# A change to a kernel

A Trainium2 kernel in Tile for eight cores. Each change is traced through the code before it is run; then its result is given, and at the end why.

## The inputs

From the reference program:

~~~python
D_MODEL = 2048
BATCH = 1
SEQ = 256
DEPTH = 1
GRID_W = 64
CTX_LEN = 256
N_HEADS_ATTN = 16
HEAD_DIM = 64
D_ATTN = N_HEADS_ATTN * HEAD_DIM
D_MIX = D_MODEL
D_CONV = D_MIX - D_ATTN
N_CONV_GROUPS = 16
CONV_WIDTH = 3
WIN_H = 8
WIN_W = 16
ROW_BLOCK = 2
D_FF = 5632
ROPE_BASE = 10000.0
EPS = 1e-6
N_MOD = 9
SPLITS = (D_ATTN, 2 * D_ATTN, 3 * D_ATTN, 3 * D_ATTN + D_CONV, 3 * D_ATTN + 2 * D_CONV)
D_IN = 3 * D_ATTN + 3 * D_CONV
kernel_name = "hybrid_na_shortconv_macaron_dit_layer"
_drawn_inputs = setup_float32
def setup_float32(seed: int = 0) -> dict:
    key = jax.random.key(0)
    ks = jax.random.split(key, 24)
    f32 = jnp.float32
    L, D = DEPTH, D_MODEL
    def nrm(k, shape, s):
        return jax.random.normal(k, shape, f32) * s
    def gain(k, shape):
        return 1.0 + 0.05 * jax.random.normal(k, shape, f32)
    return {
        "x": nrm(ks[0], (BATCH, SEQ, D), 1.0),
        "c": nrm(ks[1], (BATCH, D), 1.0),
        "ctx": nrm(ks[2], (BATCH, CTX_LEN, D), 1.0),
        "c_ctx": nrm(ks[3], (D,), 1.0),
        "w_ada": nrm(ks[4], (L, D, N_MOD * D), 0.5 * D ** -0.5),
        "b_ada": nrm(ks[5], (L, N_MOD * D), 0.02),
        "ff1_norm": gain(ks[6], (L, D)),
        "ff1_w_in": nrm(ks[7], (L, D, 2 * D_FF), D ** -0.5),
        "ff1_w_out": nrm(ks[8], (L, D_FF, D), D_FF ** -0.5),
        "mix_norm": gain(ks[9], (L, D)),
        "w_in": nrm(ks[10], (L, D, D_IN), D ** -0.5),
        "q_norm": gain(ks[11], (L, HEAD_DIM)),
        "k_norm": gain(ks[12], (L, HEAD_DIM)),
        "rpb": nrm(ks[13], (L, N_HEADS_ATTN, 2 * WIN_H - 1, 2 * WIN_W - 1), 0.1),
        "conv_w": nrm(ks[14], (L, CONV_WIDTH, D_CONV), CONV_WIDTH ** -0.5),
        "conv_b": nrm(ks[15], (L, D_CONV), 0.02),
        "out_norm_attn": gain(ks[16], (L, D_ATTN)),
        "out_norm_conv": gain(ks[17], (L, D_CONV)),
        "w_out": nrm(ks[18], (L, D_MIX, D), D_MIX ** -0.5),
        "ff2_norm": gain(ks[19], (L, D)),
        "ff2_w_in": nrm(ks[20], (L, D, 2 * D_FF), D ** -0.5),
        "ff2_w_out": nrm(ks[21], (L, D_FF, D), D_FF ** -0.5),
    }
def setup_float32(seed=0):
    import zlib
    import numpy as np
    out = dict(_drawn_inputs(seed))
    spreads = {}
    factors = {'ff1_norm': 7.116,
     'mix_norm': 2.911,
     'q_norm': 8.0,
     'k_norm': 8.0,
     'rpb': 40.716,
     'conv_b': 64.0,
     'out_norm_attn': 25.79,
     'out_norm_conv': 25.75,
     'ff2_norm': 8.0}
    for name, (base, spread) in spreads.items():
        noise = np.random.default_rng([zlib.crc32(name.encode()), seed]).standard_normal(out[name].shape)
        drawn = base * np.exp(spread * noise) if base else spread * noise
        out[name] = __import__('jax').numpy.asarray(drawn.astype(out[name].dtype))
    for name, factor in factors.items():
        out[name] = (out[name] * factor).astype(out[name].dtype)
    return out
def setup_inputs():
    return {k: jnp.asarray(v).astype(jnp.bfloat16) for k, v in setup_float32(0).items()}
~~~

## The kernel

This version passes the check below. Parts that the changes do not touch are left out, as marked.

~~~python
import numpy as np
import ml_dtypes
import concourse.bass as bass
import concourse.tile as tile
from concourse import mybir
BF = mybir.dt.bfloat16
F32 = mybir.dt.float32
F16 = mybir.dt.float16
HS = 2.0 ** -6
ALU = mybir.AluOpType
ACT = mybir.ActivationFunctionType
AX = mybir.AxisListType
GROUPS = [list(range(8))]
D = 2048
EPS = 1e-6
_ALL = ("core_a", "core_b", "hbm")
def input_shard_spec():
    return {
        "ff1_norm": (None, _ALL),
        "mix_norm": (None, _ALL),
        "ff2_norm": (None, _ALL),
        "rpb": (None, _ALL, None, None),
        "conv_w": (None, None, _ALL),
        "conv_b": (None, _ALL),
        "out_norm_attn": (None, _ALL),
        "out_norm_conv": (None, _ALL),
        "ff1_w_out": (None, _ALL, None),
    }
def _tables():
# ... lines 30 to 35 left out
    rope = np.stack([np.tile(cs.T, (2, 1)), np.tile(sn.T, (2, 1))], 1).astype(np.float32)
# ... lines 37 to 41 left out
    mask = np.tile(m, (2, 4))[::-1]
# ... lines 43 to 49 left out
def kernel(tc, ins, outs):
# ... lines 51 to 55 left out
    SYNC = mybir.DependencyInfo(mybir.DependencyClass.Sync, mybir.DependencyReason.DATA)
    ET = mybir.EngineType
# ... lines 58 to 63 left out
    ):
        def T(shape, dt=F32, name=None, tag=None, pool=ap, **kw):
            return pool.tile(shape, dt, name=name, tag=tag or name, **kw)
        nbank = [0]
        rot = list(range(8))
        def PS(shape, dt=F32, bank=None):
            b = rot[nbank[0] % len(rot)] if bank is None else bank
            nbank[0] += bank is None
            return pp.tile(shape, dt, name=f"bank{b}", tag=f"bank{b}")
        hist = []
        DEPTH = [4]
        def bulk(out, in_, depth=None, after=None):
            depth = depth or DEPTH[0]
            i = nc.sync.dma_start(out=out, in_=in_)
            if len(hist) >= depth:
                tc.add_manual_dep(i.ins, hist[-depth].ins.name, SYNC, reason="throttle")
            if after is not None:
                tc.add_manual_dep(i.ins, after.ins.name, SYNC, reason="throttle")
            hist.append(i)
            return i
# ... lines 84 to 102 left out
        ADA_SLOT = {1: "wq0", 0: "wq1", 4: "wm0", 3: "wm1", 2: "wm2", 5: "ada", 7: ("ffin9", "ffin11", "ffin13", "ffin15"), 6: ("ffin8", "ffin10", "ffin12", "ffin14"), 8: "ada"}
        def load_ada(j, after=None):
            if isinstance(ADA_SLOT[j], tuple):
                ada_sb[j] = [wp.tile([128, 4, 256], BF, name=f"ada{j}_{q}", tag=t) for q, t in enumerate(ADA_SLOT[j])]
                for q, t in enumerate(ada_sb[j]):
                    bulk(t[:], wada[:, q * 4:(q + 1) * 4, bass.ds(pid * 256 + j * 2048, 256)])
                return
            t = wp.tile([128, 16, 256], BF, name=f"ada{j}", tag=ADA_SLOT[j])
            for hf in range(2):
                bulk(t[:, hf * 8:(hf + 1) * 8, :], wada[:, hf * 8:(hf + 1) * 8, bass.ds(pid * 256 + j * 2048, 256)], after=after)
                after = None
            ada_sb[j] = t
# ... lines 115 to 118 left out
        def load_brow(j, tag):
            brow[j] = T([1, 256], BF, f"brow{j}", tag=tag)
            return nc.sync.dma_start(out=brow[j][:], in_=ins["b_ada"][:, bass.ds(pid * 256 + j * 2048, 256)])
# ... lines 122 to 126 left out
        eyf = T([128, 128], F32, "eyf", pool=cp)
        w1v = ins["ff1_w_in"][0].rearrange("(k p) (s c) -> p k s c", p=128, s=2)
        w2v = ins["ff2_w_in"][0].rearrange("(k p) (s c) -> p k s c", p=128, s=2)
        def load_ffin(v, nm, ks, ts, after=None):
            for k in ks:
                t = wp.tile([128, 2, 704], BF, name=f"{nm}{k}", tag=f"ffin{k}")
                bulk(t[:], v[:, k, :, bass.ds(pid * 704, 704)], after=after)
                after = None
                ts[k] = t
        w1 = {}
        load_ffin(w1v, "w1_", range(3), w1)
        w1o = [wp.tile([128, 2, 2048], BF, name=f"w1o{i}", tag=f"wq{i}") for i in (2,)]
# ... lines 139 to 149 left out
        def ars(dst, src, scale, nm):
            nc.scalar.activation(dst, src, ACT.Abs_reciprocal_sqrt, bias=eps[nm][:], scale=scale)
# ... lines 152 to 171 left out
        def norm_a(i, t, nm):
            ss = T([128, 1], F32, f"{nm}ss{i}")
            junk = T([128, 2048], BF, f"junk{nm}{i}", tag="snd0")
            nc.scalar.activation(junk[:], t[:], ACT.Square, accum_out=ss[:])
            rs = T([128, 1], F32, f"{nm}rs{i}")
            if nm == "x":
                ars(rs[:], ss[:], 1.0 / D, "o")
            else:
                rsqrt(rs[:], ss[:], 1.0 / D, EPS, [128, 1], f"{nm}{i}")
            nc.vector.tensor_scalar(t[:].bitcast(F16), t[:], rs[:], None, ALU.mult)
        def norm_b(xT, i, t):
            t16 = t[:].bitcast(F16)
            for g in range(2):
                ps = PS([128, 8, 128], F16)
                for k in range(8):
                    kk = g * 8 + k
                    nc.tensor.transpose(ps[:, k, :], t16[:, kk * 128:(kk + 1) * 128], ident16[:])
                (nc.vector.tensor_copy if g else nc.scalar.copy)((xT[g][:, :, i * 128:(i + 1) * 128] if isinstance(xT, list) else xT[:, g * 8:(g + 1) * 8, i * 128:(i + 1) * 128]), ps[:])
# ... lines 190 to 205 left out
        def ada_mm(j, bank=None, hs=(0, 1), ps=None):
            ps = PS([128, 2, 2], F32, bank) if ps is None else ps
            for h in hs:
                for k in range(16):
                    nc.tensor.matmul(ps[:, h, :], lhsT=ada_sb[j][:, k, h * 128:(h + 1) * 128], rhs=csv[:, k, :], start=(k == 0), stop=(k == 15))
            return ps
        class AdaVec:
            def __init__(self, j, tags, nv=1):
                self.j, self.k, self.n = j, 0, nv
                self.acc = [T([128, 256], F32, f"acc{a}{j}", tag=tags[a]) for a in range(2)]
                self.out = [T([128, 256], F16, f"accx{a}") for a in range(2)]
            def step(self, n):
                for i in range(self.k, self.k + n):
                    k, v, a = (i, 0, i % 2) if self.n == 1 else (i // 2, i % 2, i % 2)
                    w = ada_sb[self.j]
                    w = w[k // 4][:, k % 4, :] if isinstance(w, list) else w[:, k, :]
                    c = csf[:, k, v:v + 1]
                    dst = self.out[a] if i >= 16 * self.n - 2 else self.acc[a]
                    if i < 2:
                        nc.vector.tensor_scalar(dst[:], w, c, None, ALU.mult)
                    else:
                        nc.vector.scalar_tensor_tensor(dst[:], w, c, self.acc[a][:], ALU.mult, ALU.add)
                self.k += n
            def cols(self, bank=None, ps=None):
                ps = PS([128, 2, 2], F32, bank) if ps is None else ps
                sets = [self.out] if self.n == 1 else [[o] for o in self.out]
                c = 3 - len(sets)
                for h in range(2):
                    for v, outs in enumerate(sets):
                        for a, o in enumerate(outs):
                            nc.tensor.matmul(ps[:, h, v:v + c], lhsT=o[:, h * 128:(h + 1) * 128], rhs=ones[:, 0:c], start=(a == 0), stop=(a == len(outs) - 1))
                return ps
            def row(self, *a, **kw):
                return sum_row(self.j, [o[:] for o in self.out], *a, **kw)
        def sum_row(j, outs, name, dt, mul, tag=None, bank=None):
            ps = PS([128, 256], F32, bank)
            for a, o in enumerate(outs):
                nc.tensor.matmul(ps[:], lhsT=ones[:], rhs=o, start=(a == 0), stop=False)
            nc.tensor.matmul(ps[:], lhsT=ones[0:1, :], rhs=brow[j][:], start=False, stop=True)
            o = T([128, 256], dt, name, tag=tag)
            nc.scalar.activation(o[:], ps[:], ACT.Copy, scale=mul)
            return o
        class AdaProd(AdaVec):
            def __init__(self, j, tags, nv=1, pool=ap, outs=("tb1", "rbc")):
                self.j, self.k, self.n, self.sums = j, 0, nv, []
                self.m = 32 // len(tags) // 2
                self.pr = [T([128, self.m, 256], F16, f"pr{j}{a}", tag=t, pool=pool) for a, t in enumerate(tags)]
                self.out = [T([128, 256], F16, f"accy{a}", tag=outs[a]) for a in range(nv)]
            def step(self, n):
                for i in range(self.k, self.k + n):
                    (v, k), m = divmod(i, 16), self.m
                    w = ada_sb[self.j]
                    w = w[k // 4][:, k % 4, :] if isinstance(w, list) else w[:, k, :]
                    nc.scalar.activation(self.pr[k // m][:, k % m, :], w, ACT.Copy, scale=csf[:, k, v:v + 1])
                    if k % m == m - 1:
                        self.sums += [(v, k // m, h) for h in (4, 2, 1) if 2 * h <= m] + ([(v, k // m, 0)] if k >= m else [])
                self.k += n
            def add(self, n=1):
                for _ in range(min(n, len(self.sums))):
                    v, q, h = self.sums.pop(0)
                    p, o = self.pr[q], self.out[v]
                    if h == 0:
                        nc.vector.tensor_tensor(o[:], o[:], p[:, 0, :], ALU.add)
                    elif h == 1:
                        nc.vector.tensor_tensor(p[:, 0, :] if q else o[:], p[:, 0, :], p[:, 1, :], ALU.add)
                    else:
                        nc.vector.tensor_tensor(p[:, 0:h, :], p[:, 0:h, :], p[:, h:2 * h, :], ALU.add)
        def bias2(j, b=None):
            src = (pt[:, 12:30] if b is None else b[:]).rearrange("p (c j) -> p j c", c=2)[:, j]
            return src.unsqueeze(2).to_broadcast([128, 2, 2])
        def ada_scale(j, grow, dst, mul=1.0, bank=None, ps=None):
            ps = ada_mm(j, bank) if ps is None else ps
            t = T([128, 2, 2], F32, f"adat{j}")
            nc.vector.tensor_tensor(t[:], ps if isinstance(ps, bass.AP) else ps[:], bias2(j, pb1), ALU.add)
            g = pt[:, grow:grow + 2].unsqueeze(2).to_broadcast([128, 2, 2])
            if mul != 1.0:
                nc.vector.scalar_tensor_tensor(dst, t[:], float(mul), g, ALU.mult, ALU.mult)
            else:
                nc.vector.tensor_tensor(dst, t[:], g, ALU.mult)
        def ada_shift(j, dst, bank=None):
            ps = ada_mm(j, bank)
            return nc.vector.tensor_tensor(dst, ps[:], bias2(j), ALU.add)
        def ada_gate(j, dst, mul):
            ps = ada_mm(j)
            nc.vector.tensor_tensor(dst, ps[:], bias2(j), ALU.add)
            if mul != 1.0:
                nc.vector.tensor_scalar(dst, dst, mul, None, ALU.mult)
        def ag(out, in_, pat, stream=None, extra=()):
            pairs = [(out, in_, pat)] + list(extra)
            with tc.collective(replica_groups=GROUPS, shared_outs=[o for o, _, _ in pairs], sems=1, stream=stream) as cc:
                (recv,) = cc.sems
                n = 0
                for o, i, p in pairs:
                    n += cc.remote_dma_broadcast_einops(o, i, remote_sem=recv, repeat=p, sizes={"a": 4, "p": 16} if "(a p)" in p else None)
                cc.wait_inc(recv, n, acquire=[o for o, _, _ in pairs])
        def ag2(out, in_, out2, in2, mid=None):
            with tc.collective(replica_groups=GROUPS, shared_outs=[out, out2], sems=2) as cc:
                r0, r1 = cc.sems
                n0 = cc.remote_dma_broadcast_einops(out, in_, remote_sem=r0, repeat="R p f -> S p R f")
                if mid:
                    mid()
                n1 = cc.remote_dma_broadcast_einops(out2, in2, remote_sem=r1, repeat="R p f -> S p R f")
                cc.wait_inc(r0, n0, acquire=[out])
                cc.wait_inc(r1, n1, acquire=[out2])
        def a2a(out, in_, stream=None):
            with tc.collective(replica_groups=GROUPS, shared_outs=[out], sems=1, stream=stream) as cc:
                (recv,) = cc.sems
                n = cc.remote_dma_broadcast_einops(out, in_, remote_sem=recv, rearrange="R p S f -> S p R f")
                cc.wait_inc(recv, n, acquire=[out])
        def keep_warm(n, src=None, bank=None):
            ps = PS([128, 512], F32, bank)
            for _ in range(n):
                nc.tensor.matmul(ps[:], lhsT=ident, rhs=xt[0][:, 0:512].bitcast(F16) if src is None else src, start=True, stop=True)
# ... lines 319 to 326 left out
        def modulate_k(dst, src, mods, k, v):
            g, b = mods[:, k // 2, k % 2, v:v + 1], mods[:, k // 2, k % 2, 2 + v:3 + v]
            if k % 2:
                return nc.scalar.activation(dst, src, ACT.Identity, bias=b, scale=g)
            return nc.vector.tensor_scalar(dst, src, g, b, ALU.mult, ALU.add)
        def lhs_in(w, k, f):
            c = f * 128 if f < 5 else (768 + (f - 5) * 128 if f < 10 else 640)
            return w[k][:].rearrange("p s c -> p (s c)")[:, c:c + 128]
# ... lines 335 to 339 left out
        def silu_to(src, n, nm, p=128):
            t = T([128, n], F32, nm, tag={"s5x": "s50", "s5c": "s51"}.get(nm, nm))
            nc.scalar.activation(t[:p], src, ACT.Silu)
            return t
        def swiglu(dst, s, lo, hi):
            nc.vector.scalar_tensor_tensor(dst[0:64], lo, HS, s[0:64], ALU.mult, ALU.mult)
            if hi is not None:
                nc.vector.scalar_tensor_tensor(dst[64:128], hi, HS, s[64:128], ALU.mult, ALU.mult)
# ... lines 348 to 360 left out
        tc.add_manual_dep(i.ins, hist[-1].ins.name, SYNC, reason="throttle")
# ... lines 362 to 382 left out
        w1o = [wp.tile([128, 2, 2048], BF, name=f"w1o{i}", tag=f"wq{i}") for i in range(2)] + w1o
# ... lines 384 to 386 left out
        wo = wp.tile([128, 16, 256], BF, name="wo", tag="wo")
        wov = ins["w_out"][0].rearrange("(k p) c -> p k c", p=128)
        wmix = [wp.tile([128, 16, 2, 128], BF, name=f"wmix{i}", tag=f"wm{i}") for i in range(3)]
# ... lines 390 to 393 left out
        def load_mix(i, pieces=range(8), after=None):
            for p in pieces:
                k, s = p % 4 * 4, p // 4
                bulk(wmix[i][:, k:k + 4, s, :], wmv[:, k:k + 4, 2 * i + s, bass.ds(pid * 128, 128)], after=after)
                after = None
# ... lines 399 to 428 left out
            def __init__(self, w, h, n, nm):
                self.w, self.h, self.n, self.nm = w, h, n, nm
                ps = PS([128, n], F32)
                for k in range(16):
                    nc.tensor.matmul(ps[:], lhsT=lhs_in(w, k, 10), rhs=h(k), start=(k == 0), stop=(k == 15))
                self.prev = ps[64:128, :]
                self.s5 = silu_to(ps[0:64, :], n, f"s5{nm}", 64)
            def pair(self, i, dst, dst5):
                n = self.n
                ps = PS([128, 2, n], F32)
                for s in range(2):
                    for k in range(16):
                        nc.tensor.matmul(ps[:, s, :], lhsT=lhs_in(self.w, k, 5 * s + i), rhs=self.h(k), start=(k == 0), stop=(k == 15))
                s = silu_to(ps[:, 0, :], n, f"sil{i % 2}")
                swiglu(dst, s, self.prev, ps[0:64, 1, :])
                self.prev = ps[64:128, 1, :]
                if i == 4:
                    swiglu(dst5, self.s5, self.prev, None)
# ... lines 447 to 461 left out
        def mods_done():
            nc.vector.tensor_scalar(gate1[:], a2.cols()[:], 0.5 / HS, None, ALU.mult)
            nc.vector.scalar_tensor_tensor(gate1[:], bias2(2), 0.5 / HS, gate1[:], ALU.mult, ALU.add)
            nc.vector.tensor_tensor(s2[:], a3.cols()[:], bias2(3), ALU.add)
            shx.shift(s2[:, :, 0])
            shc.shift(s2[:, :, 1])
# ... lines 468 to 478 left out
        EV, OD = range(0, 16, 2), (range(1, 12, 2), range(13, 16, 2))
        class FF2In:
            def __init__(self, w, h, n, nm):
                self.w, self.h, self.n, self.nm = w, h, n, nm
                self.ps0 = PS([128, n + 1], F32)
            def first(self, ks):
                for k in ks:
                    nc.tensor.matmul(self.ps0[:], lhsT=lhs_in(self.w, k, 10), rhs=self.h(k)[:, 0:self.n + 1], start=(k == 0), stop=(k == 15), skip_group_check=True)
            def begin(self, rb):
                n, self.rb, ps = self.n, rb, self.ps0
                bi = T([128, 1], F32, f"ffb5{self.nm}")
                nc.scalar.copy(bi[:], ps[:, n:n + 1])
                t = T([128, n], F32, f"fft5{self.nm}", tag="cgs")
                nc.vector.tensor_tensor(t[:], ps[:, 0:n], rb, ALU.mult)
                self.prev = (t[64:128], bi[64:128])
                self.s5 = T([128, n], F32, f"s5{self.nm}", tag=f"s5{self.nm[-1]}")
                nc.scalar.activation(self.s5[0:64], t[0:64], ACT.Silu, bias=bi[0:64], scale=1.0)
            def pair(self, i, ks, ps=None):
                n = self.n
                ps = PS([128, 2, n + 1], F32) if ps is None else ps
                for s in range(2):
                    for k in ks:
                        nc.tensor.matmul(ps[:, s, :], lhsT=lhs_in(self.w, k, 5 * s + i), rhs=self.h(k)[:, 0:n + 1], start=(k == 0 and s == 0), stop=(k == 15), skip_group_check=True)
                return ps
# ... lines 503 to 515 left out
        def shard_T(src, nm):
            o = T([128, 2, 256], F32, nm)
            ps = PS([128, 2, 256], BF)
            for h in range(2):
                for t in range(2):
                    nc.tensor.transpose(ps[:, h, t * 128:(t + 1) * 128], src[:, t, h * 128:(h + 1) * 128], ident)
            nc.scalar.copy(o[:], ps[:])
            return o
        perm16 = T([128, 128], F16, "perm16", pool=cp)
        nc.vector.tensor_copy(perm16[:], cbf[:, 384:512])
        qg = T([128, 2], F32, "qg")
# ... lines 527 to 530 left out
        cgb = T([128, 2], F32, "cgb")
        nc.vector.tensor_scalar(cgb[:, 0:1], pt[:, 7:8], 1.0 / HS, None, ALU.mult)
        nc.vector.tensor_tensor(cgb[:, 1:2], pt[:, 7:8], pt[:, 11:12], ALU.mult)
        ars(warm[:], ones[:, 0:1], 1.0, "o")
# ... lines 535 to 540 left out
        def ff1_out_part(hid, half, snd, Ss):
            for S in Ss:
                d = S * 2 + half
                ps = PS([128, 256], F32)
                for k in range(6):
                    nc.tensor.matmul(ps[:], lhsT=w1o[k // 2][:, k % 2, d * 128:(d + 1) * 128], rhs=hid[:, k, :], start=(k == 0), stop=(k == 5))
                i = (nc.vector.tensor_copy if S % 2 else nc.scalar.copy)(snd[:, S, :], ps[:])
            return i
        def resid(dst, rcv, base, gate, fill=()):
            fill = list(fill) + [lambda: None] * 3
            nc.vector.tensor_tensor(rcv[:, 0:4, :], rcv[:, 0:4, :], rcv[:, 4:8, :], ALU.add)
            fill[0]()
            nc.vector.tensor_tensor(rcv[:, 0:2, :], rcv[:, 0:2, :], rcv[:, 2:4, :], ALU.add)
            fill[1]()
            nc.vector.tensor_tensor(rcv[:, 0, :], rcv[:, 0, :], rcv[:, 1, :], ALU.add)
            nc.vector.scalar_tensor_tensor(dst, rcv[:, 0, :], gate, base, ALU.mult, ALU.add)
        def stats_col(dst, srcs, n, bank=None, copy=None):
            m = n // 128
            ps = PS([128, m], F32, bank)
            for t in range(m):
                for i, q in enumerate(srcs):
                    nc.tensor.matmul(ps[:, t:t + 1], lhsT=q[:, t * 128:(t + 1) * 128], rhs=ones[:, 0:1], start=(i == 0), stop=(i == len(srcs) - 1))
            return (copy or nc.vector.tensor_copy)(dst, ps[:])
        def rstd_cols(r8, m, nm):
            r = T([128, m], F32, f"rc{nm}")
            nc.vector.tensor_reduce(r[:], r8.rearrange("p r m -> p m r"), AX.X, ALU.add)
            rsqrt(r[:], r[:], HS * HS / D, HS * HS * EPS, [128, m], f"c{nm}")
            return r
        def diags(r, m, first=0):
            dg = [T([128, 128], F32, f"dg{first + j}") for j in range(m)]
            for j in range(m):
                nc.vector.tensor_scalar(dg[j][:], eyf[:], r[:, j:j + 1], None, ALU.mult)
            return dg
        def bcast_diags(dst, dg, bank=None):
            ps = PS([128, len(dg), 128], F32, bank)
            for j, d in enumerate(dg):
                nc.tensor.matmul(ps[:, j, :], lhsT=onesf[:], rhs=d[:], start=True, stop=True)
            nc.scalar.copy(dst, ps[:])
        def bcast_cols(dst, r, m, nm):
            bcast_diags(dst, diags(r, m))
        FT = {"x": "xnT", "f0": "tok0", "f1": "tok1"}
        class Share:
            def __init__(self, n, nm):
                self.n, self.nm, self.m = n, nm, n // 128
                self.xb = T([128, 2, n + 2], F16, f"xb{nm}")
                self.sq = T([128, 2, n], BF, f"sq{nm}", tag="hsqq" if nm == "f1" else "sq")
                if nm == "c":
                    self.hf = [T([128, 8, n + 2], F16, f"full{nm}{h}", tag=("cnTa", "cnTb")[h]) for h in range(2)]
                    self.h = lambda k: self.hf[k % 2][:, k // 2, :]
                else:
                    self.full = T([128, 8, 2, n + 2], F16, f"full{nm}", tag=FT[nm])
                    self.h = lambda k: self.full[:, k // 2, k % 2, :]
                self.bufs()
            def shift(self, sh):
                nc.vector.tensor_copy(self.xb[:, :, self.n:self.n + 2], sh.unsqueeze(2).to_broadcast([128, 2, 2]))
            def half(self, h, x1, gm):
                i = nc.vector.tensor_scalar(self.xb[:, h, 0:self.n], x1, gm, None, ALU.mult)
                nc.scalar.activation(self.sq[:, h, :], x1, ACT.Square)
                return i
            def bufs(self):
                self.r8 = T([128, 8, self.m], F32, f"r8{self.nm}")
                self.col = T([128, self.m], F32, f"col{self.nm}")
            def stats(self, copy=None, bank=None):
                return stats_col(self.col[:], [self.sq[:, 0, :], self.sq[:, 1, :]], self.n, bank, copy=copy)
            def ap(self, h=None):
                if h is None:
                    return self.full[:].rearrange("p r h f -> p r (h f)"), self.xb[:].rearrange("p h f -> p (h f)")
                return self.hf[h][:], self.xb[:, h, :]
            def rstd(self):
                return rstd_cols(self.r8[:], self.m, self.nm)
        for qt in range(2):
            nc.vector.tensor_tensor(bias[:, qt], bias[:, qt], mask.unsqueeze(1).to_broadcast([128, 2, 256]), ALU.add)
        GA = "R p f -> S p R f"
        A2 = "R p S f -> S p R f"
        x1 = xTs
        x1c = cTs
        shx = Share(256, "x")
        shc = Share(256, "c")
        rx = [T([128, 8, 256], F16, f"rcvx{h}", tag=f"rcv{h}") for h in range(2)]
        rc = [T([128, 8, 256], F16, f"rcvc{h}", tag=f"tok{h}") for h in range(2)]
        cx = tc.collective(replica_groups=GROUPS, sems=9,
                           shared_outs=[t[:] for t in rx + rc] + [shx.full[:], shx.r8[:], shc.hf[0][:], shc.hf[1][:], shc.r8[:]])
        cc = cx.__enter__()
        sm = cc.sems
        LO, HI = range(4), range(4, 8)
        last = [None]
        def send(hid, half, rcv, sem, mid={}):
            snd = T([128, 8, 256], F16, f"snd{half}")
            for S in range(8):
                last[0] = ff1_out_part(hid, half, snd, range(S, S + 1))
                if S in mid:
                    mid[S]()
            return cc.remote_dma_broadcast_einops(rcv[half][:], snd[:], remote_sem=sem, rearrange=A2)
        grow = []
        def row5():
            return sum_row(5, [p5[:, a, :] for a in range(2)], "grow", F16, 1.0)
        a7 = AdaVec(7, ("ta0", "tb0"))
        a6 = AdaProd(6, ("ffin1", "ffin3", "ffin5", "ffin7"), pool=wp, outs=("yc",))
        def a67(n7, n6, d=0):
            a7.step(n7)
            a6.step(n6)
            a6.add(d)
        n = send(hidx, 0, rx, sm[0], {0: mods_done, 3: lambda: a67(1, 0), 4: lambda: a67(1, 0), 5: lambda: a67(1, 1), 6: lambda: a67(1, 1), 7: lambda: a67(1, 1)})
        cc.wait_inc(sm[0], n, acquire=[rx[0][:]])
        n = send(hidx, 1, rx, sm[1], {S: lambda: a67(1, 1) for S in range(8)})
        resid(x1[:, 0, :], rx[0], xTs[:, 0, :], gate1[:, 0, 0:1])
        shx.half(0, x1[:, 0, :], g2[:, 0, 0:1])
        cc.wait_inc(sm[1], n, acquire=[rx[1][:]])
        def x_res():
            resid(x1[:, 1, :], rx[1], xTs[:, 1, :], gate1[:, 1, 0:1])
            shx.half(1, x1[:, 1, :], g2[:, 1, 0:1])
            o, i = shx.ap()
            return cc.remote_dma_broadcast_einops(o, i, remote_sem=sm[2], repeat=GA)
        nx = []
        g3 = T([128, 2, 2], F32, "g3")
        s3 = T([128, 2, 2], F32, "s3")
        nc0 = send(hidc, 0, rc, sm[4], {0: lambda: a67(1, 1), 1: lambda: a67(1, 1), 2: lambda: (a67(1, 1), grow.append(row5())),
                                        3: lambda: nx.append(x_res()), 4: lambda: a67(0, 1), 5: lambda: a67(0, 1), 6: lambda: a67(0, 0, 3), 7: lambda: a67(0, 0, 3)})
        load_mix(1, range(3, 6), after=last[0])
# ... lines 660 to 666 left out
        for S in range(1, 8):
            snd_last = ff1_out_part(hidc, 1, snd, range(S, S + 1))
            if S < 4:
                a6.add(2)
        nc1 = cc.remote_dma_broadcast_einops(rc[1][:], snd[:], remote_sem=sm[5], rearrange=A2)
        cc.wait_inc(sm[4], nc0, acquire=[rc[0][:]])
        def core_sum(r8, m, nm):
            r = T([128, m], F32, f"cs{nm}")
            last[0] = nc.vector.tensor_reduce(r[:], r8.rearrange("p r m -> p m r"), AX.X, ALU.add)
            return r
        rcx = core_sum(shx.r8[:], 2, "x")
        load_mix(1, range(6, 8), after=last[0])
        ars(rcx[:], rcx[:], HS * HS / D, "d")
        qT = T([128, 256], F16, "qT")
        kT = T([128, 512], F16, "kT")
        vv = T([128, 4, 128], BF, "vv")
        rbx = T([128, 256], F32, "rbx")
        def proj(s, h, ks=range(16), ps=None, bank=None):
            ks, ks0 = list(ks), 0
            ps = PS([128, 257], F32, bank) if ps is None else ps
            for k in ks:
                assert k == 0 or ps is not None
                nc.tensor.matmul(ps[:], lhsT=wmix[s // 2][:, k, s % 2, :], rhs=h(k)[:, 0:257], start=(k == ks0), stop=(k == 15))
            return ps
        def scaled(ps, rb, nm, tag):
            b = T([128, 1], F32, f"b{nm}")
            if nm == "c1":
                nc.vector.tensor_scalar(b[:], ps[:, 256:257], HS, None, ALU.mult)
            else:
                nc.vector.tensor_copy(b[:], ps[:, 256:257])
            t = T([128, 256], F32, f"t{nm}", tag=tag)
            nc.vector.tensor_tensor(t[:], ps[:, 0:256], rb, ALU.mult)
            return t, b
        def head_a(ps, rb, j, nm, tag, dt):
            t, b = scaled(ps, rb, nm, tag)
            sq = T([128, 256], BF, f"hsq{nm}")
            nc.scalar.activation(sq[:], t[:], ACT.Square, bias=b[:], scale=1.0)
            g = T([128, 256], dt, f"hg{nm}")
            nc.vector.tensor_scalar(g[:], t[:], b[:], qg[:, j:j + 1], ALU.add, ALU.mult)
            return g, sq
        def head_ss(sq, bank):
            ps = PS([128, 256], F32, bank)
            nc.tensor.matmul(ps[:], lhsT=blk, rhs=sq[:], start=True, stop=True)
            return ps
        def head_sqrt(ps, nm, tag):
            r = T([128, 256], F32, f"hr{nm}", tag=tag)
            ars(r[:], ps[:], 1.0, "h")
            return r
        def head_rot_mm(g, bank):
            ps = PS([128, 256], F32, bank)
            nc.tensor.matmul(ps[:], lhsT=perm16[:], rhs=g[:], start=True, stop=True)
            return ps
        def rot_a(g, ta):
            t1 = T([128, 256], F16, "rot1", tag=ta)
            nc.vector.tensor_tensor(t1[:], g[:], rope[:, 0, :], ALU.mult)
            return t1
        def rot_b(pr, tb):
            t2 = T([128, 256], F16, "rot2", tag=tb)
            nc.vector.tensor_tensor(t2[:], pr[:], rope[:, 1, :], ALU.mult)
            return t2
        def v_T(ps, rb, nm, tag, t0):
# ... lines 728 to 733 left out
            def fin(bank):
                pv = PS([128, 2, 128], BF, bank)
                for tt in range(2):
                    nc.tensor.transpose(pv[:, tt, :], vb[:, tt * 128:(tt + 1) * 128], ident)
                return lambda: nc.scalar.copy(vv[:, t0:t0 + 2, :], pv[:])
            return fin
        BB = [rot[(nbank[0] + i) % 8] for i in range(8)]
        conv1 = proj(4, hmx, bank=BB[0])
        dgx = [T([128, 128], F32, f"dg{j}") for j in range(2)]
        def dgj(j):
            return lambda: nc.vector.tensor_scalar(dgx[j][:], eyf[:], rcx[:, j:j + 1], None, ALU.mult)
        resid(x1c[:, 0, :], rc[0], cTs[:, 0, :], gate1[:, 0, 1:2], [dgj(0), dgj(1)])
        i = shc.half(0, x1c[:, 0, :], g2[:, 0, 1:2])
# ... lines 747 to 749 left out
        cc.wait_inc(sm[5], nc1, acquire=[rc[1][:]])
        conv2 = proj(5, hmx, range(8), bank=BB[1])
        bcast_diags(rbx[:].rearrange("p (a b) -> p a b", a=2), dgx, BB[2])
        proj(5, hmx, range(8, 16), conv2)
        resid(x1c[:, 1, :], rc[1], cTs[:, 1, :], gate1[:, 1, 1:2])
        i = shc.half(1, x1c[:, 1, :], g2[:, 1, 1:2])
        load_ffin(w2v, "w2_", range(2, 16, 2), w2, after=i)
        o, i = shc.ap(1)
        nh1 = cc.remote_dma_broadcast_einops(o, i, remote_sem=sm[7], repeat=GA)
        qp = proj(0, hmx, range(12), bank=BB[3])
        here = shc.stats(nc.scalar.copy, BB[2])
        proj(0, hmx, range(12, 16), qp)
        n2 = cc.remote_dma_broadcast_einops(shc.r8[:], shc.col[:], remote_sem=sm[8], repeat=GA)
        cc.wait_inc(sm[6], nh0, acquire=[shc.hf[0][:]])
# ... lines 764 to 768 left out
        ada8 = ada_sb[8] = wp.tile([128, 16, 256], BF, name="ada8", tag=ADA_SLOT[8])
        def load_ada8(hf, after=None):
            bulk(ada8[:, hf * 8:(hf + 1) * 8, :], wada[:, hf * 8:(hf + 1) * 8, bass.ds(pid * 256 + 8 * 2048, 256)], after=after)
        load_ada8(0)
        w2l = wp.tile([128, 4, 256], BF, name="w2l", tag="w2l")
        w2ov = ins["ff2_w_out"][0].rearrange("(r f) c -> f r c", r=8)
        hmc = shc.h
        cvf = [T([128, 8, 128], BF, f"cvf{t}", tag=("snd0", "cTs")[t]) for t in range(2)]
        cvs = [T([128, 128], BF, f"cvs{t}") for t in range(2)]
        c8 = T([128, 8, 2], F32, "c8")
        ccol = T([128, 2], F32, "ccol")
        csq = T([128, 256], BF, "csq")
        af = [T([128, 8, 128], BF, f"af{qt}", tag=f"rcv{qt}") for qt in range(2)]
        a8 = [T([128, 8, 1], F32, f"a8{qt}") for qt in range(2)]
        acol = [T([128, 1], F32, f"acol{qt}") for qt in range(2)]
        ff0 = [T([128, 8, 130], F16, f"fullf0{h}", tag=("tok0", "snd1")[h]) for h in range(2)]
        xb0 = [T([128, 130], F16, f"xbf0{h}") for h in range(2)]
        ff1 = T([128, 8, 2, 130], F16, "fullf1", tag="tok1")
        xb1 = T([128, 2, 130], F16, "xbf1")
        f8 = [T([128, 16, 1], F32, "r8f0"), T([128, 8, 1], F32, "r8f1")]
        fcol = [T([128, 2], F32, "colf0"), T([128, 1], F32, "colf1")]
        cx = tc.collective(replica_groups=GROUPS, sems=9, shared_outs=[c8[:], ff1[:]] + [t[:] for t in cvf + af + a8 + ff0 + f8])
        cc = cx.__enter__()
        sm = cc.sems
        def gather(pairs, sem):
            return sum(cc.remote_dma_broadcast_einops(o, i, remote_sem=sem, repeat=GA) for o, i in pairs)
        def gate_wo(q):
            nc.gpsimd.tensor_tensor(wo[:, q * 4:q * 4 + 4, :], wo[:, q * 4:q * 4 + 4, :], grow[0][:].unsqueeze(1).to_broadcast([128, 4, 256]), ALU.mult)
        for q in range(4):
            gate_wo(q)
        c1t, c1b = scaled(conv1, rbx[:], "c1", "sil1")
        c2t, c2b = scaled(conv2, rbx[:], "c2", "tc0")
        nc.scalar.activation(c1t[:], c1t[:], ACT.Identity, bias=c1b[:], scale=HS)
        gq, sqq = head_a(qp, rbx[:], 0, "q", "ta0", F16)
        kp = proj(1, hmx, range(8), bank=BB[4])
        prq = head_rot_mm(gq, BB[5])
        ssq = head_ss(sqq, BB[6])
        proj(1, hmx, range(8, 16), kp)
        t1q = rot_a(gq, "tb0")
        nc.vector.scalar_tensor_tensor(zp[:, 1:257], c2t[:], c2b[:], c1t[:], ALU.add, ALU.mult)
        t2q = rot_b(prq, "cgs")
        rq = head_sqrt(ssq, "q", "s50")
        rcc = core_sum(shc.r8[:], 2, "c")
        ars(rcc[:], rcc[:], HS * HS / D, "d")
        nc.vector.tensor_tensor(t1q[:], t1q[:], t2q[:], ALU.add)
        nc.vector.tensor_tensor(qT[:], t1q[:], rq[:], ALU.mult)
        gk, sqk = head_a(kp, rbx[:], 1, "k", "ta1", F16)
        dgc = diags(rcc, 2)
        kcp = proj(1, hmc, range(0, 16, 2), bank=BB[7])
        x1t = [[T([128, 128], F32, "x1t0", tag="csd"), T([128, 128], F32, "x1t1", tag="xbc")], [T([128, 256], F32, "x1t2", tag="xbx")]]
        pxt = PS([128, 2, 256], F32, BB[5])
        for t in range(2):
            for h in range(2):
                nc.tensor.transpose(pxt[:, t, h * 128:(h + 1) * 128], x1[:, h, t * 128:(t + 1) * 128], eyf[:])
        prk = head_rot_mm(gk, BB[0])
        ssk = head_ss(sqk, BB[1])
        H = [slice(0, 128), slice(128, 256)]
        for h in range(2):
            nc.scalar.copy(x1t[0][h][:], pxt[:, 0, H[h]])
        nc.scalar.copy(x1t[1][0][:], pxt[:, 1, :])
        rbc = T([128, 256], F32, "rbc")
        bcast_diags(rbc[:].rearrange("p (a b) -> p a b", a=2), dgc, BB[2])
        proj(1, hmc, range(1, 16, 2), kcp)
        rk = head_sqrt(ssk, "k", "tc1")
        t1k = rot_a(gk, "tb1")
        t2k = rot_b(prk, "s51")
        nc.vector.tensor_tensor(t1k[:], t1k[:], t2k[:], ALU.add)
        nc.vector.tensor_tensor(kT[:, 0:256], t1k[:], rk[:], ALU.mult)
        gc, sqc_ = head_a(kcp, rbc[:], 1, "kc", "sil0", F32)
        UNITS = [(qt, h) for qt in range(2) for h in range(2)]
        SB = [BB[5], BB[6], BB[0], BB[3]]
        scb = {u: PS([128, 512], F32, SB[i]) for i, u in enumerate(UNITS)}
        def qk(u, lo):
            qt, h = u
            hp = slice(h * 64, (h + 1) * 64)
            ks = slice(lo * 256, (lo + 1) * 256)
            nc.tensor.matmul(scb[u][:, ks], lhsT=qT[hp, qt * 128:(qt + 1) * 128], rhs=kT[hp, ks], start=False, stop=True, skip_group_check=True)
        mx = T([128, 2, 4], F32, "mx")
        nm = T([128, 4], F32, "nm")
        def lmax(i):
            nc.vector.tensor_reduce(mx[:, 0, i:i + 1], scb[UNITS[i]][:, 0:256], AX.X, ALU.max, negate=True)
        for i, u in enumerate(UNITS):
            nc.tensor.matmul(scb[u][:, 0:256], lhsT=anti, rhs=bias[:, u[0], u[1], :], start=True, stop=False, skip_group_check=True)
        for i, u in enumerate(UNITS):
            qk(u, 0)
        vp = proj(2, hmx, range(4), bank=BB[1])
        ps76 = PS([128, 2, 2, 2], F32, BB[7])
        a7.cols(ps=ps76[:, 0])
        a6.cols(ps=ps76[:, 1])
        sskc = head_ss(sqc_, BB[4])
        proj(2, hmx, range(4, 13), vp)
        rkc = head_sqrt(sskc, "kc", "ta0")
        nc.scalar.activation(warm[:], rkc[:, 0:1], ACT.Exp, scale=0.0)
        for i in range(3):
            lmax(i)
        ada_scale(7, 4, g3[:], HS, None, ps76[:, 0])
        nc.vector.tensor_tensor(s3[:], ps76[:, 1], bias2(6), ALU.add)
        nc.vector.tensor_tensor(kT[:, 256:512], gc[:], rkc[:], ALU.mult)
        lmax(3)
        for u in UNITS:
            qk(u, 1)
        proj(2, hmx, range(13, 16), vp)
        ypc = PS([128, 256], F32, BB[2])
        for i in range(3):
            nc.tensor.matmul(ypc[:], lhsT=tap[i], rhs=zp[:, i:i + 256], start=(i == 0), stop=(i == 2))
        vcp = proj(2, hmc, bank=BB[4])
        yc = T([128, 256], F32, "yc")
        ycg = T([128, 256], F32, "ycg", tag="tb0")
        prt = [T([128, 2, 512], F16, f"pr{qt}", tag=("hidx", "hidc")[qt]) for qt in range(2)]
        sums = T([128, 4], F32, "sums")
        dgs = {}
        def soft_a(u):
            qt, h = u
            i = qt * 2 + h
            nc.vector.tensor_reduce(mx[:, 1, i:i + 1], scb[u][:, 256:512], AX.X, ALU.max, negate=True)
            nc.vector.tensor_tensor(nm[:, i:i + 1], mx[:, 0, i:i + 1], mx[:, 1, i:i + 1], ALU.min)
            nc.scalar.activation(prt[qt][:, h, :], scb[u][:], ACT.Exp, bias=nm[:, i:i + 1], accum_out=sums[:, i:i + 1])
        def soft_b(u):
            qt, h = u
            i = qt * 2 + h
            nc.vector.reciprocal(sums[:, i:i + 1], sums[:, i:i + 1])
            dgs[u] = T([128, 128], F16, f"sdg{i}")
            nc.vector.tensor_scalar(dgs[u][:], ident16[:], sums[:, i:i + 1], None, ALU.mult)
        def soft_c(u):
            qt, h = u
            ps = PS([128, 4, 128], F32, SB[qt * 2 + h])
            for kt in range(4):
                nc.tensor.matmul(ps[:, kt, :], lhsT=prt[qt][:, h, kt * 128:(kt + 1) * 128], rhs=dgs[u][:], start=True, stop=True)
            pT = T([128, 4, 128], F16, f"pT{qt}{h}", tag={(0, 0): "tb1", (1, 0): "rbc"}.get(u))
            return pT, ps
        def soft_d(u, pT):
            (nc.vector.tensor_copy if u[1] else nc.scalar.copy)(pT[0][:], pT[1][:])
            return pT[0]
        def pv(qt, pts):
            po = PS([128, 128], F32, SB[qt * 2])
            for kt in range(4):
                for h in range(2):
                    hp = slice(h * 64, (h + 1) * 64)
                    nc.tensor.matmul(po[hp], lhsT=vv[:, kt, hp], rhs=pts[h][:, kt, :], start=(kt == 0), stop=(kt == 3), skip_group_check=True)
            asn = T([128, 128], BF, f"asn{qt}")
            asq = T([128, 128], BF, f"asq{qt}")
            nc.vector.tensor_scalar(asn[:], po[:], pt[:, 6:7], None, ALU.mult)
            nc.scalar.activation(asq[:], po[:], ACT.Square)
            return asn, asq
# ... lines 913 to 918 left out
        p00, p01 = soft_c((0, 0)), soft_c((0, 1))
        conv0 = proj(3, hmx, range(2), bank=BB[7])
        vx_out = vx_fin(BB[1])
        p10, p11 = soft_c((1, 0)), soft_c((1, 1))
        proj(3, hmx, range(2, 4), conv0)
        vc_out = vc_fin(BB[4])
        proj(3, hmx, range(4, 16), conv0)
        p00 = soft_d((0, 0), p00)
        vx_out()
        p01 = soft_d((0, 1), p01)
        p10 = soft_d((1, 0), p10)
        vc_out()
        p11 = soft_d((1, 1), p11)
        nc.scalar.activation(ycg[:], ypc[:], ACT.Identity, bias=cgb[:, 1:2], scale=cgb[:, 0:1])
        nc.vector.tensor_scalar(yc[:], ypc[:], 1.0 / HS, pt[:, 11:12], ALU.mult, ALU.add)
        c0b = T([128, 1], F32, "bc0")
        nc.vector.tensor_copy(c0b[:], conv0[:, 256:257])
        c0t = T([128, 256], F32, "tc0_", tag="sil1")
        nc.vector.tensor_tensor(c0t[:], conv0[:, 0:256], rbx[:], ALU.mult)
        asn0, asq0 = pv(0, (p00, p01))
        na = [gather([(af[0][:], asn0[:])], sm[0])]
        nc.vector.scalar_tensor_tensor(yc[:], c0t[:], c0b[:], yc[:], ALU.add, ALU.mult)
        nc.scalar.activation(csq[:], yc[:], ACT.Square)
        nc.vector.scalar_tensor_tensor(cvs[0][:], c0t[:, H[0]], c0b[:], ycg[:, H[0]], ALU.add, ALU.mult)
        ncv = [gather([(cvf[0][:], cvs[0][:])], sm[2])]
        asn1, asq1 = pv(1, (p10, p11))
        i = nc.vector.scalar_tensor_tensor(cvs[1][:], c0t[:, H[1]], c0b[:], ycg[:, H[1]], ALU.add, ALU.mult)
        keep_warm(4, wo[:, 14:16, :].rearrange("p a b -> p (a b)"), SB[3])
        stats_col(acol[0][:], [asq0[:]], 128, BB[4])
        stats_col(ccol[:], [csq[:]], 256, BB[7])
        nc8 = gather([(c8[:], ccol[:])], sm[4])
        i = stats_col(acol[1][:], [asq1[:]], 128, BB[1])
        na8 = gather([(a8[t][:], acol[t][:]) for t in range(2)], sm[8])
        na.append(gather([(af[1][:], asn1[:])], sm[1]))
        load_ffin(w2v, "w2_", (9,), w2, after=i)
        ncv.append(gather([(cvf[1][:], cvs[1][:])], sm[3]))
        nc.scalar.activation(warm[:], sums[:, 0:1], ACT.Abs_reciprocal_sqrt, bias=eps["o"][:], scale=1.0)
        for h in range(2):
            nc.vector.tensor_copy(xb0[h][:, 128:130], s3[:, h, 0:1].to_broadcast([128, 2]))
        nc.vector.tensor_copy(xb1[:, :, 128:130], s3[:, :, 0].unsqueeze(2).to_broadcast([128, 2, 2]))
        cc.wait_inc(sm[0], na[0], acquire=[af[0][:]])
        cc.wait_inc(sm[2], ncv[0], acquire=[cvf[0][:]])
        cc.wait_inc(sm[4], nc8, acquire=[c8[:]])
        cc.wait_inc(sm[8], na8, acquire=[a8[t][:] for t in range(2)])
        cc.wait_inc(sm[1], na[1], acquire=[af[1][:]])
        cc.wait_inc(sm[3], ncv[1], acquire=[cvf[1][:]])
        def w_out_mm(s, src, ps, cols=slice(0, 256), rs=range(8)):
            for r in rs:
                nc.tensor.matmul(ps[:], lhsT=src[:, r, :], rhs=wo[:, s * 8 + r, cols], start=(r == 0), stop=(r == 7))
            return ps
        def rcol(r8, m, nm):
            r = core_sum(r8[:], m, nm)
            ars(r[:], r[:], 1.0 / 1024, "o")
            return r
        x2t = x1t
        pas = [w_out_mm(0, af[0], PS([128, 256], F32, SB[0]))]
        ras = [rcol(a8[t], 1, f"a{t}") for t in range(2)]
        rcs = rcol(c8, 2, "cv")
        for h in range(2):
            nc.vector.scalar_tensor_tensor(x2t[0][h][:], pas[0][:, H[h]], ras[0][:, 0:1], x1t[0][h][:], ALU.mult, ALU.add)
        pcs = [w_out_mm(1, cvf[0], PS([128, 128], F32, (SB[2], SB[3])[h]), H[h]) for h in range(2)]
        pas.append(w_out_mm(0, af[1], PS([128, 256], F32, SB[1]), rs=range(1)))
        nf = []
        junk = [T([128, 256], BF, f"jf{t}", tag="csq") for t in range(1)]
        for h in range(2):
            nc.vector.scalar_tensor_tensor(x2t[0][h][:], pcs[h][:], rcs[:, 0:1], x2t[0][h][:], ALU.mult, ALU.add)
        for h in range(2):
            px = PS([128, 128], F32, (BB[4], SB[0])[h])
            nc.tensor.transpose(px[:], x2t[0][h][:], eyf[:])
            if h == 0:
                w_out_mm(0, af[1], pas[1], rs=range(1, 3))
                nc.vector.tensor_scalar(xb0[h][:, 0:128], px[:], g3[:, h, 0:1], None, ALU.mult)
            else:
                i = nc.scalar.activation(xb0[h][:, 0:128], px[:], ACT.Copy, scale=g3[:, h, 0:1])
            nf.append(gather([(ff0[h][:], xb0[h][:])], sm[5 + h]))
        load_ffin(w2v, "w2_", (11,), w2, after=i)
        w_out_mm(0, af[1], pas[1], rs=range(3, 8))
        pc1 = w_out_mm(1, cvf[1], PS([128, 256], F32, BB[7]))
        for h in range(2):
            nc.scalar.activation(junk[0][:, 0:128], x2t[0][h][:], ACT.Square, accum_out=fcol[0][:, h:h + 1])
        nf[1] += gather([(f8[0][:].rearrange("p (r h) o -> p r (h o)", h=2), fcol[0][:])], sm[6])
        nc.vector.scalar_tensor_tensor(x2t[1][0][:], pas[1][:], ras[1][:, 0:1], x1t[1][0][:], ALU.mult, ALU.add)
        nc.vector.scalar_tensor_tensor(x2t[1][0][:], pc1[:], rcs[:, 1:2], x2t[1][0][:], ALU.mult, ALU.add)
        rot[:] = [BB[i] for i in (1, 2, 3, 7, 4, 0, 5, 6)]
        nbank[0] = 0
        cc.wait_inc(sm[5], nf[0], acquire=[ff0[0][:]])
        ff2 = FF2In(w2, lambda k: ff0[k % 2][:, k // 2, :], 128, "f0")
        ff2.first(EV)
        part0 = ff2.pair(0, EV)
        px = PS([128, 2, 128], F32, SB[1])
        for h in range(2):
            nc.tensor.transpose(px[:, h, :], x2t[1][0][:, H[h]], eyf[:])
        for h in range(2):
            xb_done = nc.vector.tensor_scalar(xb1[:, h, 0:128], px[:, h, :], g3[:, h, 0:1], None, ALU.mult)
        nf.append(gather([(ff1[:].rearrange("p r h f -> p r (h f)"), xb1[:].rearrange("p h f -> p (h f)"))], sm[7]))
        nc.scalar.activation(junk[0][:], x2t[1][0][:], ACT.Square, accum_out=fcol[1][:])
        nf[2] += gather([(f8[1][:], fcol[1][:])], sm[7])
        cc.wait_inc(sm[6], nf[1], acquire=[ff0[1][:], f8[0][:]])
        cc.wait_inc(sm[7], nf[2], acquire=[ff1[:], f8[1][:]])
        cx.__exit__(None, None, None)
        nc.scalar.activation(warm[:], g3[:, 0, 0:1], ACT.Silu)
        load_ada8(1, xb_done)
        load_ffin(w2v, "w2_", (13, 15), w2)
        for r in range(8):
            nc.sync.dma_start(out=w2l[r * 16:(r + 1) * 16], in_=ins["ff2_w_out"][0, r * 704 + 640:(r + 1) * 704, :].rearrange("(a p) c -> p a c", p=16)[:, :, bass.ds(pid * 256, 256)])
        a8v = AdaProd(8, ("rcv0", "rcv1"))
        load_brow(8, "rbx")
        a8v.step(8)
        w2o = [wp.tile([128, 2, 8, 256], BF, name=f"w2o{i}", tag=f"wq{i}") for i in range(3)]
# ... lines 1028 to 1071 left out
        def ff2_out(t, ps, cs, part=(0, 44)):
            seq = [(hid2[t][0][a // 2][:, r, a % 2, :], w2o[a // 2][:, a % 2, r, cs]) for a in range(3) for r in range(8)]
            seq += [(hid2[t][1][:, r, a, :], w2o[(3 + a) // 2][:, (3 + a) % 2, r, cs]) for a in range(2) for r in range(8)]
            seq += [(lo2[t][:, a, :], w2l[:, a, cs]) for a in range(4)]
            for i in range(*part):
                nc.tensor.matmul(ps, lhsT=seq[i][0], rhs=seq[i][1], start=(i == 0), stop=(i == 43))
        of = [T([128, 8, 256], BF, "of0", tag="rcv0"), T([128, 8, 256], BF, "of1", tag="rcv1")]
# ... lines 1079 to 1110 left out
~~~

## The check

Each version is built for the chip and then run in the instruction-level simulator with its race detector on. The run must end, and the outputs must be finite and agree with the reference within bounds. A version can fail by a data race, a semaphore race, a deadlock, NaN or inf, wrong values, a read of memory that it has not written, or a refusal by the build. The simulator fills memory that was never written with NaN and refuses most reads of bytes that still belong to an earlier tile. Tile gives a tile its slot at its first write; tiles of one tag take their slots in the order in which the code first writes them, while other ready work may be reordered; a deadlock over slots is found when the kernel is built.

## Change 1, to the kernel above

~~~diff
--- before.py
+++ after.py
@@ -816,19 +816,13 @@
         dgc = diags(rcc, 2)
         kcp = proj(1, hmc, range(0, 16, 2), bank=BB[7])
         x1t = [[T([128, 128], F32, "x1t0", tag="csd"), T([128, 128], F32, "x1t1", tag="xbc")], [T([128, 256], F32, "x1t2", tag="xbx")]]
-        pxt = PS([128, 2, 256], F32, BB[5])
-        for t in range(2):
-            for h in range(2):
-                nc.tensor.transpose(pxt[:, t, h * 128:(h + 1) * 128], x1[:, h, t * 128:(t + 1) * 128], eyf[:])
+        proj(1, hmc, range(1, 9, 2), kcp)
         prk = head_rot_mm(gk, BB[0])
         ssk = head_ss(sqk, BB[1])
         H = [slice(0, 128), slice(128, 256)]
-        for h in range(2):
-            nc.scalar.copy(x1t[0][h][:], pxt[:, 0, H[h]])
-        nc.scalar.copy(x1t[1][0][:], pxt[:, 1, :])
         rbc = T([128, 256], F32, "rbc")
         bcast_diags(rbc[:].rearrange("p (a b) -> p a b", a=2), dgc, BB[2])
-        proj(1, hmc, range(1, 16, 2), kcp)
+        proj(1, hmc, range(9, 16, 2), kcp)
         rk = head_sqrt(ssk, "k", "tc1")
         t1k = rot_a(gk, "tb1")
         t2k = rot_b(prk, "s51")
@@ -852,17 +846,12 @@
         for i, u in enumerate(UNITS):
             qk(u, 0)
         vp = proj(2, hmx, range(4), bank=BB[1])
-        ps76 = PS([128, 2, 2, 2], F32, BB[7])
-        a7.cols(ps=ps76[:, 0])
-        a6.cols(ps=ps76[:, 1])
         sskc = head_ss(sqc_, BB[4])
         proj(2, hmx, range(4, 13), vp)
         rkc = head_sqrt(sskc, "kc", "ta0")
         nc.scalar.activation(warm[:], rkc[:, 0:1], ACT.Exp, scale=0.0)
         for i in range(3):
             lmax(i)
-        ada_scale(7, 4, g3[:], HS, None, ps76[:, 0])
-        nc.vector.tensor_tensor(s3[:], ps76[:, 1], bias2(6), ALU.add)
         nc.vector.tensor_tensor(kT[:, 256:512], gc[:], rkc[:], ALU.mult)
         lmax(3)
         for u in UNITS:
@@ -943,7 +932,14 @@
         ncv = [gather([(cvf[0][:], cvs[0][:])], sm[2])]
         asn1, asq1 = pv(1, (p10, p11))
         i = nc.vector.scalar_tensor_tensor(cvs[1][:], c0t[:, H[1]], c0b[:], ycg[:, H[1]], ALU.add, ALU.mult)
-        keep_warm(4, wo[:, 14:16, :].rearrange("p a b -> p (a b)"), SB[3])
+        pxt = PS([128, 2, 256], F32, BB[2])
+        for t in range(2):
+            for h in range(2):
+                nc.tensor.transpose(pxt[:, t, h * 128:(h + 1) * 128], x1[:, h, t * 128:(t + 1) * 128], eyf[:])
+        ps76 = PS([128, 2, 2, 2], F32, SB[3])
+        a7.cols(ps=ps76[:, 0])
+        a6.cols(ps=ps76[:, 1])
+        keep_warm(2, wo[:, 14:16, :].rearrange("p a b -> p (a b)"), SB[1])
         stats_col(acol[0][:], [asq0[:]], 128, BB[4])
         stats_col(ccol[:], [csq[:]], 256, BB[7])
         nc8 = gather([(c8[:], ccol[:])], sm[4])
@@ -953,6 +949,11 @@
         load_ffin(w2v, "w2_", (9,), w2, after=i)
         ncv.append(gather([(cvf[1][:], cvs[1][:])], sm[3]))
         nc.scalar.activation(warm[:], sums[:, 0:1], ACT.Abs_reciprocal_sqrt, bias=eps["o"][:], scale=1.0)
+        for h in range(2):
+            nc.vector.tensor_copy(x1t[0][h][:], pxt[:, 0, H[h]])
+        nc.vector.tensor_copy(x1t[1][0][:], pxt[:, 1, :])
+        ada_scale(7, 4, g3[:], HS, None, ps76[:, 0])
+        nc.vector.tensor_tensor(s3[:], ps76[:, 1], bias2(6), ALU.add)
         for h in range(2):
             nc.vector.tensor_copy(xb0[h][:, 128:130], s3[:, h, 0:1].to_broadcast([128, 2]))
         nc.vector.tensor_copy(xb1[:, :, 128:130], s3[:, :, 0].unsqueeze(2).to_broadcast([128, 2, 2]))
~~~

### Trace

1. The diff, hunk by hunk.
 - Hunk 1a removes `pxt` on `BB[5]`, its four transposes of `x1`, and three `nc.scalar.copy` into `x1t` (tags `csd`, `xbc`, `xbx`).
 - Hunk 1b splits `proj(1, hmc, range(1, 16, 2), kcp)` into `range(1, 9, 2)` (earlier) and `range(9, 16, 2)`; it writes bank `BB[7]`.
 - Hunk 2 removes `ps76` on `BB[7]`, `a7.cols`, `a6.cols`, the `ada_scale(7, ...)` that writes `g3`, and the write of `s3`.
 - Hunk 3 puts `pxt` on `BB[2]`, `ps76` on `SB[3]` (= `BB[3]`), and turns `keep_warm(4, ..., SB[3])` into `keep_warm(2, ..., SB[1])` (= `BB[6]`).
 - Hunk 4 puts the `x1t` copies on VectorE, and `g3` and `s3`, before the `xb0` tail copies.

2. The split of `kcp`. In `proj`, `ks, ks0 = list(ks), 0` and `start=(k == ks0), stop=(k == 15)`. First call: k = 0, 2, ..., 14, start at 0. Second: 1, 3, 5, 7, no start and no stop. Third: 9, 11, 13, 15, stop at 15. All sixteen values occur once, and the passed `ps` keeps the tile. The groups between (`prk` `BB[0]`, `ssk` `BB[1]`, `bcast_diags` `BB[2]`) sit in other banks, so no `first_mm` touches `BB[7]`.

3. Can the odd k now read `hf[1]` before it has arrived? `nh1` is sent on `sm[7]`; the wait is among left-out lines. No `wait_inc` appears between the new and the old place of the odd part, so any wait that stood before the old place stands before the new one. `proj` still reads after the same acquire.

4. Banks emptied. `BB[5]`: `prq`, formerly `pxt`, then `scb[(0,0)]`; removing the middle tile leaves `scb` waiting for `rot_b(prq, ...)`, which is enough. `BB[7]`: `kcp`, formerly `ps76`, then `conv0`; `conv0` waits for the readers of `kcp` in `head_a` (through `scaled`).

5. `pxt` on `BB[2]`. Size is 2·256·4 = 2048 bytes, one bank exactly. The previous tile there is `ypc`, read by the ScalarE `ycg` line and by `nc.vector.tensor_scalar(yc[:], ypc[:], ...)`. So the transposes wait for that write of `yc`. The next user of `BB[2]` is `ff2.pair(0, EV)`: after `rot[:]` is reset with `nbank[0] = 0`, `FF2In` takes `BB[1]` and the pair takes `BB[2]`. It follows the three VectorE reads of `pxt`, which depend on nothing later.

6. `ps76` on `BB[3]`. Earlier tiles: `qp`, `scb[(1,1)]`, the `soft_c((1, 1))` tile, whose reader is the VectorE copy in `soft_d`. Later: `pcs[1]`. `ps76` is read by `ada_scale` and the `s3` add, both before `pcs` in code. Within it, `a7.cols` runs h = 0: start at a = 0, stop at a = 1; h = 1 alike; `a6.cols` has one matmul per h. Each group closes before the next starts, so clearing bits over the bank loses nothing, as the Trainium skill's PSUM page says that only bits are cleared, not data.

7. `keep_warm` on `BB[6]`: the previous tile is `soft_c((0, 1))`, read by `soft_d`; the next is `pas[1]`. The warm tile is written twice with start and stop and read by nobody. Its `rhs` is 2·256 = 512 columns, legal.

8. The moved reads of `a6.out` and `a7.out`. `a7.out` has tags `accx0` and `accx1`; no printed tile between the two places uses them. `a6` has `outs=("yc",)`, so its `accy0` tile lies in tag `yc`. The tile `yc = T([128, 256], F32, "yc")` shares that tag and is written before the new `a6.cols` in code. Does `a6.cols` read bytes of `yc`? A tile's release depends on all of its accessors, and `a6.cols` is one. If the tag has one slot (the pool line is left out), the write of `yc` must wait for `a6.cols`. The bytes are thus protected, and the question turns into one of a cycle.

9. Following the cycle. `yc` write ← `a6.cols`. `a6.cols` ← `a6.out` (finished by `a6.add`, long before), `ones`, and the slot of `ps76`. `ps76` ← release of the `soft_c((1, 1))` tile ← `soft_d((1, 1), p11)` ← `prt[1]`, `dgs`, `scb`. None of these reads `yc`, `csq` or `pxt`. The pT tile of (1,1) has its own tag; (0,0) and (1,0) use `tb1` and `rbc`, neither of which waits for `yc` in the printed lines. So the dependency graph from `a6.cols` does not return to `yc`.

10. Does TensorE's order make a cycle? `pxt` transposes ← release of `ypc` ← `yc` write ← `a6.cols`, and in code the transposes come before `a6.cols`. If both were held in code order on TensorE, that would be a deadlock. They write tiles of different tags (`BB[2]` and `BB[3]`) and share no data. Only first writes within one tag are bound to code order; ready work may pass. `a7.cols` and `a6.cols` become ready while the transposes do not, so they can be issued first, and then `yc`, then `pxt`.

11. VectorE likewise: `yc` is written before `c0b`, `c0t`, `asn0` and `cvs` in code. Those have no slot or data from `yc` (`cvs` reads `c0t`, `c0b`, `ycg`). They can pass the blocked write. `asn0` reads `po` on `SB[0]`, and `pv(1)` uses `SB[2]`, neither of which `yc` gates. `csq`, `ccol` and the send on `sm[4]` come later, all behind `yc`, and `a6.cols` does not wait for any of them.

12. Do the peers close a cycle? Every core runs the same order; `a6.cols` needs nothing received in the second collective (`sm` counts unchanged: no gather added or removed). The manual dependencies printed nearby, `load_ffin(..., (9,), ..., after=i)`, hang on `acol[1]` and lead forward only.

13. `x1t`, `g3`, `s3` before their first reads. `x1t` is read in the `x2t` lines after the waits; `g3` at `xb0[h][:, 0:128]`; `s3` at the two copies directly after the new writes. All writes come earlier in code. `x1 = xTs` is last written by `resid`; no printed tile takes a tag for it between. Tags `xbc` and `xbx` held the `Share` send buffers, whose sends end earlier. `x1t` is fp32 on both sides, and VectorE may read PSUM with one PSUM input; `ada_scale` gives `ps76[:, 0]` with SBUF `bias2`, legal.

14. Weighing. Values, banks, semaphores and operands close. The riskiest new access is the read of `accy0` by `a6.cols` after the code has written `yc` in the same tag. It is closed by the dependence of `yc`'s slot on that read, together with `a6.cols` having no path back to `yc`. What remains is the chance that the scheduler does not let `a6.cols` pass the blocked `pxt` transposes, which would give a slot deadlock at build. The forecast is a pass, with deadlock as the main alternative.

Verdict before the run: it passes the check (chance of passing: 62 in 100).

### Result

The version deadlocked.

~~~text
concourse.bass_interp.DeadlockException: Deadlock detected!
Tile yc_1812 (needed by I-1907, InstTensorScalarPtr from kernel.py::922) is waiting for a slot of tag 'yc' (without tag= or offset=, a tile's tag is its name) of pool 'act' (bufs=1); all of that tag's slots are held by accy0_1131.
Tile bank4_1944 (needed by I-1945, InstMatmult from kernel.py::938) is waiting for a slot of tag 'bank4' (without tag= or offset=, a tile's tag is its name) of pool 'ps' (bufs=1); all of that tag's slots are held by bank4_1791.
If the tiles on a line above must be live at the same time, raise bufs= for their tag or give some of them another tag.
Core 0, ins I-1909, InstTensorCopy from kernel.py::924 deadlocked waiting for instruction I-1907, InstTensorScalarPtr from kernel.py::922 to start in instruction I-1909
Core 0, ins I-1911, InstTensorTensor from kernel.py::926 deadlocked waiting for instruction I-1909, InstTensorCopy from kernel.py::924 to start in instruction I-1911
Core 0, ins I-1923, InstTensorScalarPtr from kernel.py::899 deadlocked waiting for instruction I-1911, InstTensorTensor from kernel.py::926 to start in instruction I-1923
Core 0, ins I-1924, InstActivation from kernel.py::900 deadlocked waiting for instruction I-1923, InstTensorScalarPtr from kernel.py::899 to complete in instruction I-1924
Core 0, ins I-1925, InstRemoteDMABroadcastHostgenTriggerAnt from kernel.py::794 deadlocked waiting for instruction I-1923, InstTensorScalarPtr from kernel.py::899 to complete in instruction I-1925
Core 0, ins I-1926, InstTensorScalarPtr from kernel.py::929 deadlocked waiting for instruction I-1907, InstTensorScalarPtr from kernel.py::922 to complete in instruction I-1926
Core 0, ins I-1926, InstTensorScalarPtr from kernel.py::929 deadlocked waiting for instruction I-1911, InstTensorTensor from kernel.py::926 to complete in instruction I-1926
[cut]
~~~

## Trying a fix

Tile `yc_1812` (line 922, first write of `yc`) waits for the one slot of tag `yc`, held by `accy0_1131`, which is `a6.out` until `a6.cols` has read it. Tile `bank4_1944` (line 938, the `pxt` transposes) waits for `bank4_1791`, which is `ypc`, still to be read by line 922. The change places `a6.cols` behind those transposes on TensorE, and the queue does not let it pass, so the loop that step 10 drew does close. The printed waits to start (I-1909 on I-1907) show VectorE keeping order too; the message is cut. `a6.cols` must precede the write of `yc`. Placing `ps76` and both `cols` right after `soft_d((1, 1), p11)` frees `SB[3]` first and keeps the late `pxt`, `g3` and `s3`.

~~~diff
--- before.py
+++ after.py
@@ -919,4 +919,7 @@
         vc_out()
         p11 = soft_d((1, 1), p11)
+        ps76 = PS([128, 2, 2, 2], F32, SB[3])
+        a7.cols(ps=ps76[:, 0])
+        a6.cols(ps=ps76[:, 1])
         nc.scalar.activation(ycg[:], ypc[:], ACT.Identity, bias=cgb[:, 1:2], scale=cgb[:, 0:1])
         nc.vector.tensor_scalar(yc[:], ypc[:], 1.0 / HS, pt[:, 11:12], ALU.mult, ALU.add)
@@ -937,7 +940,4 @@
             for h in range(2):
                 nc.tensor.transpose(pxt[:, t, h * 128:(h + 1) * 128], x1[:, h, t * 128:(t + 1) * 128], eyf[:])
-        ps76 = PS([128, 2, 2, 2], F32, SB[3])
-        a7.cols(ps=ps76[:, 0])
-        a6.cols(ps=ps76[:, 1])
         keep_warm(2, wo[:, 14:16, :].rearrange("p a b -> p (a b)"), SB[1])
         stats_col(acol[0][:], [asq0[:]], 128, BB[4])
~~~

Each wait now points backwards in code: `ps76` waits for the VectorE copy in `soft_d((1, 1), p11)`, `yc` for `a6.cols`, and `pxt` for the readers of `ypc`. `ps76` stays live on `SB[3]` across `pv(0)` and `pv(1)`, which use `SB[0]` and `SB[2]`, until `g3` and `s3` are written, before `pcs[1]`. No count, tag or space total changes. The remaining risk is a left-out line that reuses the storage of `xTs` or `pb1` before the moved reads; that seems unlikely. Chance of passing: 88 in 100.

The patched version passed the check.

The pass confirms that taking the `cols` calls before the write of `yc` opens the loop. The patch cures the fault, and `g3`, `s3` and `pxt` keep their late places. It gives up running both `cols` after `pv(1)`: they now stand before `pv(0)` on TensorE. Another tag in `outs=("yc",)` would be another place to mend. The forecast's doubt about `xTs` and `pb1` was a guess at left-out lines; the patched version was not run on a chip.

## Why change 1 failed

The deciding rule, from the message and the code: a slot stays held until its tile's last accessor has run, and here an instruction blocked on a slot held those behind it on its engine. The TensorE hold is inferred from the code and borne out by the run of the patch; the message prints the same kind of hold on VectorE. Before the change `a6.cols` stood ahead of the first write of `yc`.

On a chip. The build stops while the instructions are being ordered, so no program exists and nothing reaches a chip.

The trace in hindsight. Step 10 went wrong. It found both slot waits and wrote "If both were held in code order on TensorE, that would be a deadlock", then closed the case with "ready work may pass". That some ready work may be reordered was taken as a promise that `a6.cols` would overtake blocked transposes, and nothing was checked for it.

Step 11 repeated this on VectorE, where it let `c0b`, `c0t` and `asn0` "pass the blocked write"; the message shows that engine holding them.

Step 9 followed data and slots, so it stopped one edge short of the cycle, and step 14's "no path back to `yc`" carried the gap over. Steps 5 and 8 were right about who holds `BB[2]` and tag `yc`. Step 14 named the right alternative but ranked it second.

The printed order was enough to raise the alarm: first the write of `yc`, then the transposes that need `ypc` released, and after them `a6.cols`, which frees the slot that `yc` needs.

To carry over. When a change moves a tile's last reader below the first write of another tile in the same one-slot tag, trace the slot waits together with code order on each engine; do not count on ready work overtaking a blocked instruction to break the loop.
